# A change to a kernel

A Trainium2 kernel in Tile. Each change is traced through the code before it is run; then its result is given, and at the end why.

## The reference

~~~python
import math
import jax, jax.numpy as jnp
from jax import lax
import numpy as np
D_MODEL = 2048
BATCH = 1
SEQ = 256
DEPTH = 1
N_HEADS = 16
QK_NOPE_DIM = 128
ROPE_DIM = 64
V_HEAD_DIM = 128
Q_LORA_RANK = 512
KV_LORA_RANK = 512
MLA_WIDTH = N_HEADS * V_HEAD_DIM
CONV_WIDTH = D_MODEL
CONV_K = 3
ROPE_THETA = 10000.0
RMS_EPS = 1e-6
BLOCK_Q = 128
IN_SPLIT = [
    Q_LORA_RANK,
    KV_LORA_RANK,
    ROPE_DIM,
    MLA_WIDTH,
    CONV_WIDTH,
    CONV_WIDTH,
    CONV_WIDTH,
    CONV_WIDTH,
    D_MODEL,
    D_MODEL,
]
IN_TOTAL = sum(IN_SPLIT)
kernel_name = "hybrid_mla_shortconv_gated_merge"
def _rmsnorm(x, g):
    xf = x.astype(jnp.float32)
    r = lax.rsqrt(jnp.mean(xf * xf, axis=-1, keepdims=True) + RMS_EPS)
    return (xf * r * g.astype(jnp.float32)).astype(x.dtype)
def _rope_tables(positions):
    inv_freq = ROPE_THETA ** (-jnp.arange(0, ROPE_DIM, 2, dtype=jnp.float32) / ROPE_DIM)
    ang = positions.astype(jnp.float32)[..., None] * inv_freq
    return jnp.cos(ang), jnp.sin(ang)
def _apply_rope(x, cos, sin):
    xf = x.astype(jnp.float32)
    x1, x2 = jnp.split(xf, 2, axis=-1)
    out = jnp.concatenate([x1 * cos - x2 * sin, x1 * sin + x2 * cos], axis=-1)
    return out.astype(x.dtype)
def _causal_mla_attention(q_nope, q_rope, k_nope, k_rope, v):
    b, s, h, _ = q_nope.shape
    nb = s // BLOCK_Q
    scale = 1.0 / math.sqrt(QK_NOPE_DIM + ROPE_DIM)
    qn_blocks = q_nope.reshape(b, nb, BLOCK_Q, h, QK_NOPE_DIM).transpose(1, 0, 2, 3, 4)
    qr_blocks = q_rope.reshape(b, nb, BLOCK_Q, h, ROPE_DIM).transpose(1, 0, 2, 3, 4)
    key_pos = jnp.arange(s, dtype=jnp.int32)
    def one_block(args):
        qn, qr, blk = args
        sc = (jnp.einsum('bqhd,bkhd->bhqk', qn, k_nope)
              + jnp.einsum('bqhr,bkr->bhqk', qr, k_rope)).astype(jnp.float32) * scale
        q_pos = blk * BLOCK_Q + jnp.arange(BLOCK_Q, dtype=jnp.int32)
        mask = key_pos[None, :] <= q_pos[:, None]
        sc = jnp.where(mask[None, None], sc, -jnp.inf)
        p = jax.nn.softmax(sc, axis=-1).astype(v.dtype)
        return jnp.einsum('bhqk,bkhd->bqhd', p, v)
    out = lax.map(one_block, (qn_blocks, qr_blocks, jnp.arange(nb, dtype=jnp.int32)))
    return out.transpose(1, 0, 2, 3, 4).reshape(b, s, h, V_HEAD_DIM)
def setup_inputs(seed: int = 0) -> dict:
    key = jax.random.key(seed)
    ks = jax.random.split(key, 16)
    f32 = jnp.float32
    def w(k, shape, fan_in):
        return jax.random.normal(k, shape, f32) * (fan_in ** -0.5)
    def gain(k, n):
        return 1.0 + 0.02 * jax.random.normal(k, (n,), f32)
    x = jax.random.normal(ks[0], (BATCH, SEQ, D_MODEL), f32)
    start = jax.random.randint(ks[1], (BATCH, 1), 0, 1024, dtype=jnp.int32)
    positions = start + jnp.arange(SEQ, dtype=jnp.int32)[None, :]
    return {
        "x": x,
        "positions": positions,
        "pre_norm_g": gain(ks[2], D_MODEL),
        "w_in": w(ks[3], (D_MODEL, IN_TOTAL), D_MODEL),
        "q_a_norm_g": gain(ks[4], Q_LORA_RANK),
        "w_q_b": w(ks[5], (Q_LORA_RANK, N_HEADS * (QK_NOPE_DIM + ROPE_DIM)), Q_LORA_RANK),
        "kv_a_norm_g": gain(ks[6], KV_LORA_RANK),
        "w_kv_b": w(ks[7], (KV_LORA_RANK, N_HEADS * (QK_NOPE_DIM + V_HEAD_DIM)), KV_LORA_RANK),
        "conv_w": w(ks[8], (CONV_K, CONV_WIDTH), CONV_K),
        "w_o_mla": w(ks[9], (MLA_WIDTH, D_MODEL), MLA_WIDTH),
        "w_o_conv": w(ks[10], (CONV_WIDTH, D_MODEL), CONV_WIDTH),
        "w_out": w(ks[11], (D_MODEL, D_MODEL), D_MODEL),
        "post_norm_g": gain(ks[12], D_MODEL),
    }
def reference(x, positions, pre_norm_g, w_in, q_a_norm_g, w_q_b, kv_a_norm_g, w_kv_b,
              conv_w, w_o_mla, w_o_conv, w_out, post_norm_g):
    b, s, _ = x.shape
    cos, sin = _rope_tables(positions)
    for _layer in range(DEPTH):
        h = _rmsnorm(x, pre_norm_g)
        proj = jnp.einsum('bsd,de->bse', h, w_in)
        cuts = [int(c) for c in np.cumsum(IN_SPLIT)[:-1]]
        (q_a, c_kv, k_rope, z_mla, c_in, b_gate, c_gate, z_conv,
         g_mla, g_conv) = jnp.split(proj, cuts, axis=-1)
        q = jnp.einsum('bsr,re->bse', _rmsnorm(q_a, q_a_norm_g), w_q_b)
        q = q.reshape(b, s, N_HEADS, QK_NOPE_DIM + ROPE_DIM)
        q_nope, q_rope = q[..., :QK_NOPE_DIM], q[..., QK_NOPE_DIM:]
        kv = jnp.einsum('bsr,re->bse', _rmsnorm(c_kv, kv_a_norm_g), w_kv_b)
        kv = kv.reshape(b, s, N_HEADS, QK_NOPE_DIM + V_HEAD_DIM)
        k_nope, v = kv[..., :QK_NOPE_DIM], kv[..., QK_NOPE_DIM:]
        q_rope = _apply_rope(q_rope, cos[:, :, None, :], sin[:, :, None, :])
        k_rope = _apply_rope(k_rope, cos, sin)
        attn = _causal_mla_attention(q_nope, q_rope, k_nope, k_rope, v)
        attn = attn.reshape(b, s, MLA_WIDTH) * jax.nn.silu(z_mla)
        y_mla = jnp.einsum('bse,ed->bsd', attn, w_o_mla)
        u = c_gate * c_in
        u_pad = jnp.pad(u, ((0, 0), (CONV_K - 1, 0), (0, 0)))
        conv = sum(conv_w[k] * u_pad[:, k:k + s] for k in range(CONV_K))
        y_conv = jnp.einsum('bse,ed->bsd', b_gate * conv * jax.nn.silu(z_conv), w_o_conv)
        merged = jax.nn.sigmoid(g_mla) * y_mla + jax.nn.sigmoid(g_conv) * y_conv
        out = jnp.einsum('bsd,de->bse', merged, w_out)
        x = x + _rmsnorm(out, post_norm_g)
    return x
_drawn_inputs = setup_inputs
def setup_inputs(seed=0):
    import zlib
    import numpy as np
    out = dict(_drawn_inputs(seed))
    spreads = {}
    factors = {'q_a_norm_g': 8.0, 'kv_a_norm_g': 8.0, 'post_norm_g': 4.103}
    for name, (base, spread) in spreads.items():
        noise = np.random.default_rng([zlib.crc32(name.encode()), seed]).standard_normal(out[name].shape)
        drawn = base * np.exp(spread * noise) if base else spread * noise
        out[name] = __import__('jax').numpy.asarray(drawn.astype(out[name].dtype))
    for name, factor in factors.items():
        out[name] = (out[name] * factor).astype(out[name].dtype)
    return out
~~~

## The kernel

This version passes the check below. Parts that the changes do not touch are left out, as marked.

~~~python
import math
from contextlib import ExitStack
import numpy as np
import concourse.bass as bass
import concourse.tile as tile
from concourse import mybir
from concourse._compat import with_exitstack
from concourse.masks import make_causal_mask, make_identity
F32 = mybir.dt.float32
F32R = mybir.dt.float32r
I32 = mybir.dt.int32
AF = mybir.ActivationFunctionType
ALU = mybir.AluOpType
PSUM = bass.MemoryType.PSUM
P = 128
S = 256
NT = S // P
D = 2048
KD = D // P
H = 16
# ... lines 21 to 23 left out
R = 512
# ... lines 25 to 27 left out
HV = 4
# ... lines 29 to 32 left out
UNIT = 2048
LINE = 32
HALF = UNIT // 2
SQ = S // 4
XW = S + R
PV = {}
# ... lines 39 to 53 left out
    for _ in range(n):
# ... lines 55 to 65 left out
def tile_layer(ctx: ExitStack, tc: tile.TileContext, xw, w0, xb, x, pos, pvec, post_g, wc, wz, wcv, wkr, wqk, wqr, wv, cwr, wsq, xf, out):
# ... lines 67 to 69 left out
    const = ctx.enter_context(tc.tile_pool(name="const", bufs=1))
# ... lines 71 to 77 left out
    wpool = ctx.enter_context(tc.tile_pool(name="wpool", bufs=1))
# ... lines 79 to 81 left out
    def add(ap, width=UNIT):
# ... lines 83 to 94 left out
    order = []
# ... lines 96 to 104 left out
        elif i in ("a", "r", "v"):
# ... lines 106 to 118 left out
    def load_raw(i):
# ... lines 120 to 125 left out
        elif i in (1, 2):
            pieces = [(j * XW, (j + 1) * XW, xb[2 * i - 1 + j]) for j in range(2)]
        elif i in u_first:
# ... lines 129 to 140 left out
    def split_unit(i):
        t, w = raws.pop(i), plan[i][1]
        parts = []
        if i == u_kr:
            t = t[:, :w].rearrange("p (k c) -> p k c", k=KD)
            for h in range(2):
                both = wpool.tile([P, HALF], F32R, name=f"whi{i}_{h}", tag="whi", bufs=5)
                both = both[:, :].rearrange("p (k j c) -> p k j c", k=KD // 2, j=2)
                ks = slice(h * KD // 2, (h + 1) * KD // 2)
                split_act(both[:, :, 0], both[:, :, 1], t[:, ks])
                parts.append(both.rearrange("p k j c -> p k (j c)"))
            splits[i] = parts
# ... lines 153 to 162 left out
        for h in range(0, w, HALF):
            n = min(HALF, w - h)
            if u_out[3, 0] <= i < u_out[3, 3]:
                both = spool.tile([P, 2, HALF], F32R, name=f"whl{i}_{h}", tag=LAST[len(last_parts)], bufs=1)
                last_parts.append(both)
                hi, lo = both[:, 0, :], both[:, 1, :]
            else:
                hi = wpool.tile([P, HALF], F32R, name=f"whi{i}_{h}", tag="whi", bufs=5)
                lo = wpool.tile([P, HALF], F32R, name=f"wlo{i}_{h}", tag="wlo", bufs=5)
            split_act(hi[:, :n], lo[:, :n], t[:, h : h + n], i in (u_head[0][1], *u_first, *u_d[0][2][:2]), i in (u_grp["r", 0], u_grp["v", 0], u_head[0][0]))
            parts.append((hi, lo))
        splits[i] = parts
# ... lines 175 to 187 left out
    def pieces(parts):
        def piece(j, n):
            o = j * n
            h, o = o // HALF, o % HALF
            return parts[h][0][:, o : o + n], parts[h][1][:, o : o + n]
# ... lines 193 to 200 left out
    def products(items, **kw):
        for ps, (ah, al), (bh, _), first, _ in items:
            matmul(ps, ah, bh, start=first, stop=False, **kw)
            matmul(ps, al, bh, start=False, stop=False, **kw)
        for ps, (ah, _), (_, bl), _, last in items:
            matmul(ps, ah, bl, start=False, stop=last, **kw)
    def first_parts(blocks):
        for ps, w, both, first, _ in blocks:
            matmul(ps[:, :], w[0], both, start=first, stop=False)
    def second_parts(blocks):
        for ps, w, both, _, last in blocks:
            matmul(ps[:, :S], w[1], both[:, :S], start=False, stop=last)
    def split_act(hi, lo, src, keep=False, later=False):
        a = nc.scalar.activation(hi, src, AF.Copy)
        b = nc.vector.tensor_tensor(lo, src, hi.bitcast(F32), op=ALU.subtract)
        if keep:
            tc.keep_in_program_order(a)
        if keep or later:
            tc.keep_in_program_order(b)
    pv = const.tile([P, -(-PV_N // LINE) * LINE + S], F32, name="pv")
    nc.scalar.dma_start(out=pv[:, :], in_=pvec)
    x_first = pv[:, -(-PV_N // LINE) * LINE :]
    def col(name, k=0):
        o, _ = PV[name]
        return pv[:, o + k : o + k + 1]
    const.tile([P, P], F32, name="place")
    mhalf = const.tile([P, 1], F32, name="mhalf")
    nc.gpsimd.memset(mhalf[:, :], -0.5)
    hpi = const.tile([P, 1], F32, name="hpi")
    nc.gpsimd.memset(hpi[:, :], math.pi / 2)
    warm = const.tile([P, 1], F32, name="warm")
    nc.scalar.activation(warm[:, :], mhalf[:, :], AF.Sigmoid)
    idle = bank("idle", tag="st", bufs=1)
    one = nc.const_aps.tensor(1.0, [P, P], F32)
# ... lines 235 to 242 stand in the diff
    r_col, r_sq = r_both[:, :NT], r_both[:, NT : 2 * NT]
    main = ctx.enter_context(ExitStack())
    hp = main.enter_context(tc.tile_pool(name="hp", bufs=1, reuse_waits="tile"))
    def both_tile(n, i):
        return hp.tile([P, 4, 2 * S], F32R, name=f"{n}_both{i}", tag=f"both{i}", bufs=1)
    class Both:
        def __init__(self, n):
            self.tiles = [both_tile(n, i) for i in range(4)]
        def __getitem__(self, key):
            p, k, s = key
            return self.tiles[k // 4][p, k % 4, s]
    x_both = Both("x")
    fstack = ctx.enter_context(ExitStack())
    fp = fstack.enter_context(tc.tile_pool(name="fp", bufs=1, side="right"))
    at_f = fp.tile([P, H, S], F32, name="at_f")
    cv_f = fp.tile([P, KD, S], F32, name="cv_f")
    bstack = ctx.enter_context(ExitStack())
    bp = bstack.enter_context(tc.tile_pool(name="bp", bufs=1, side="right"))
    estack = main.enter_context(ExitStack())
    early_pool = estack.enter_context(tc.tile_pool(name="early_pool", bufs=1))
    lstack = ctx.enter_context(ExitStack())
# ... lines 264 to 269 stand in the diff
    for o in (0, 2 * P):
        make_causal_mask(nc, mask[:, o : o + P], mask_val=MASKED)
    lat_f = {n: at_f[:, 4 * i : 4 * i + 4, :].rearrange("p (t k) s -> p t (k s)", t=NT) for i, n in enumerate(("qa", "ckv"))}
    kr_f, kr_g = at_f[:, 8, :], at_f[:, 9, :]
    x_tok = cv_f[:, :, :].rearrange("p (t k) s -> p t (k s)", t=NT)
    n = 2 * XW // S
    for i, area in enumerate((cv_f[:, :n, :], cv_f[:, n : 2 * n, :], at_f[:, H - n :, :])):
        early[u_qa[3 + i]] = area.rearrange("p k s -> p (k s)")
    def temp(name, shape=(P, S), dt=F32, bufs=2, tag=None):
        tag, n = tag or name.rstrip("0123456789_"), shape[-1]
        if n % LINE == 0:
            return bp.tile(list(shape), dt, name=name, tag=tag, bufs=bufs)
        return bp.tile([P, -(-n // LINE) * LINE], dt, name=name, tag=tag, bufs=bufs)[:, :n]
    def turned(src, via, n, far=None, queue=nc.gpsimd):
        via = via[:, : P * n]
        v = via.rearrange("p (q k x) -> p q k x", q=4, k=n)
        nc.vector.transpose(v.rearrange("p q k x -> p k q x"), src)
        if far is None:
            far = dram.tile([P, P * n], F32, name="far", tag=f"far{n}", bufs=4)[:, :]
        def go():
            f = far.rearrange("(q y) (i m) -> i y q m", q=4, i=4)
            for i in range(4):
                m = via[32 * i : 32 * i + 32, :].rearrange("y (q m) -> y q m", q=4)
                tc.keep_in_program_order(queue.dma_start(out=f[i], in_=m))
        def come(dst):
            tc.keep_in_program_order(queue.dma_start(out=dst, in_=far))
        return go, come
# ... lines 297 to 300 left out
    def split_scaled(dst, src, k):
        if k < 3:
            a = nc.vector.tensor_scalar(dst[:, k, :S], src, col("pre_g", k), None, op0=ALU.mult)
# ... lines 304 to 306 left out
        tc.keep_in_program_order(
            nc.vector.scalar_tensor_tensor(
                dst[:, k, S:], src, col("pre_g", k), dst[:, k, :S].bitcast(F32), op0=ALU.mult, op1=ALU.subtract
            )
        )
    def squares(name, chunks):
        ss = temp(f"ss_{name}", (P, NT), tag="rms_s")
        for t, (src, junk) in enumerate(chunks):
# ... lines 315 to 322 left out
    def input_norm():
        ss = squares("x", [(x_tok[:, t, :], x_tok[:, t, :]) for t in range(NT)])
        v = temp("v_x", (P, NT), tag="rms_v")
        nc.vector.tensor_scalar(v[:, :], ss[:, :], 1.0 / D, EPS, op0=ALU.mult, op1=ALU.add)
        inverse_root(r_col[:, :], v[:, :])
        nc.vector.tensor_tensor(r_sq[:, :], r_col[:, :], r_col[:, :], op=ALU.mult)
        rt = temp("r_turned", (P, LINE), bufs=1)
        temp("pad_n", (P, S - LINE), bufs=1)
# ... lines 331 to 340 left out
    def whole(dst, ps):
        t = temp("half")
        nc.scalar.activation(t[:, :], ps[:, S:], AF.Copy)
        nc.vector.tensor_tensor(dst, ps[:, :S], t[:, :], op=ALU.add)
    def rows(dst):
        tc.keep_in_program_order(nc.vector.tensor_tensor(dst, dst, r_x[:, :], op=ALU.mult))
    for n, shape, bufs in (("qn_hi", (P, HG, S), 1), ("qn_lo", (P, HG, S), 1), ("kn", (P, 2, HG, S), 1), ("qr", (P, HG, S), 2)):
        for i in range(bufs):
            temp(f"{n}_place{i}", shape, F32R, bufs, tag=n)
    for n in ("rp_a", "rp_b"):
        temp(f"{n}_place", bufs=1, tag=n)
    tables_pi = temp("ta_i", (P, SQ), I32, 1)
    def tables():
        pi = tables_pi
        y, n1, n2, r = (temp(f"ta_{n}", (P, SQ), bufs=1) for n in "ymnr")
        def scale(*a, **kw):
            tc.keep_in_program_order(nc.gpsimd.tensor_scalar(*a, **kw))
        def minus(*a):
            tc.keep_in_program_order(nc.gpsimd.tensor_tensor(*a, op=ALU.subtract))
        tc.keep_in_program_order(nc.gpsimd.tensor_copy(y[:, :], pi[:, :]))
        scale(r[:, :], y[:, :], col("freq"), None, op0=ALU.mult)
        def less(r, n, c):
            scale(y[:, :], n[:, :], c, None, op0=ALU.mult)
# ... lines 364 to 366 left out
        scale(y[:, :], r[:, :], inv, None, op0=ALU.mult)
        scale(n1[:, :], y[:, :], big, big, op0=ALU.add, op1=ALU.subtract)
        minus(n2[:, :], y[:, :], n1[:, :])
        scale(n2[:, :], n2[:, :], small, small, op0=ALU.add, op1=ALU.subtract)
        for w, c in TERMS:
            less(r, (n1, n2)[w], c)
        scale(n1[:, :], r[:, :], inv, small, op0=ALU.mult, op1=ALU.add)
        scale(n1[:, :], n1[:, :], small, None, op0=ALU.subtract)
# ... lines 375 to 397 left out
    def rope(src, dst, keep=False):
# ... lines 399 to 414 left out
    def latent_norm(name, pss, then=None):
# ... lines 416 to 425 left out
        for t in range(NT):
            nc.scalar.activation(f[:, t, :], pss[t][:, :], AF.Copy, scale=r[:, t : t + 1])
            go, _ = turned(f[:, t, :], temp("cw", (P, 512), bufs=2), 4, far[:, t * R : (t + 1) * R], nc.sync)
# ... lines 429 to 476 left out
    def pair(name, shape, bufs=1):
# ... lines 478 to 552 left out
    def softmax(h, sc, wide_sc, behind):
# ... lines 554 to 566 left out
        nb = temp("nb", (P, NT))
# ... lines 568 to 570 left out
        nc.vector.tensor_scalar(nb[:, :], mx[:, :], -SCALE, None, op0=ALU.mult)
# ... lines 572 to 578 left out
        for t in range(NT):
            o = slice(t * P, (2 * t + 1) * P)
            nc.vector.tensor_scalar(p[:, o], p[:, o], rs[:, t : t + 1], None, op0=ALU.mult)
        go, come = turned(p[:, :], temp("via", (P, 3 * P), bufs=1), 3)
        go()
        return p, lambda: come(p[:, :])
    def turn(p):
        pt = temp("pt", (P, 2, 3 * P), F32R, 1)
# ... lines 587 to 589 left out
    def values(h, pt):
# ... lines 591 to 594 left out
        both = o[:, :].rearrange("p (i q) -> p i q", i=2)
        mm = matmul
        mm(both, vv[0][:, 0, vs], pt[:, :, :S], start=True, stop=False)
# ... lines 598 to 600 left out
        mm(both[:, :, P:], vv[0][:, 1, vs], pt[:, :, S:], start=False, stop=True)
        at = at_t[:, h // HV, :, :].rearrange("p t (i k x) -> p t i k x", i=4, k=HV)[:, :, :, j, :]
        f = temp("f")
        whole(f[:, :], o)
        nc.vector.tensor_tensor(at, f[:, :].rearrange("p (t i x) -> p t i x", t=NT, i=4), at, op=ALU.mult)
# ... lines 606 to 611 left out
    far_at, far_cv, far_m = (
        [dram.tile([P, NT * 512], F32, name=f"far_{n}{g}") for g in range(4)] for n in ("at", "cv", "m")
# ... lines 614 to 621 left out
    def gates(v, i):
        if i == 0:
            z_ps["now"] = [bank(f"z{v}_{t}") for t in range(NT)]
        quarter(z_ps["now"], take(u_gate[v][i]), i)
    def gates_done(v):
        for t in range(NT):
            ps, g, r = z_ps["now"][t], at_t[:, v, t, :], r_col[:, t : t + 1]
            nc.scalar.activation(g, ps[:, :], AF.Sigmoid, scale=r)
            now = nc.vector.scalar_tensor_tensor(g, ps[:, :], r, g, op0=ALU.mult, op1=ALU.mult)
            if v == 0:
                tc.keep_in_program_order(now)
    def gates_turn(v, t):
        g = at_t[:, v, t, :]
        go, come = turned(g, temp("cw", (P, 512), bufs=2), 4)
        go()
        return lambda: come(g)
    cv_t = cv_f[:, :, :].rearrange("p (j t k) s -> p j t (k s)", j=4, t=NT)
    cv_ps = {}
    def channels(h, i):
        if i == 0:
            cv_ps["now"] = [bank(f"cv{h}_{t}", tag="cv", bufs=2) for t in range(NT)]
        quarter(cv_ps["now"], take(u_head[h][i]), i)
        if h == H - 2 and i in (0, 2):
            u = u_first[i // 2]
            tc.keep_in_program_order(nc.sync.dma_start(out=early[u][:, :], in_=plan[u][0]))
        if i == 3:
            if h == H - 1:
# ... lines 649 to 653 left out
    def channels_done(j, n):
        for t in range(NT):
            ps, r = cv_ps["now"][t], r_col[:, t : t + 1]
            w, u = cv_w[:, t, :], cv_t[:, j, t, :]
            if n == 0:
                nc.scalar.activation(u, ps[:, :], AF.Copy, scale=r)
            elif n == 1:
                nc.vector.scalar_tensor_tensor(u, ps[:, :], r, u, op0=ALU.mult, op1=ALU.mult)
            elif n == 2:
                nc.scalar.activation(w, ps[:, :], AF.Copy, scale=r)
            else:
                g = temp("cg", (P, 512), bufs=1)
                nc.scalar.activation(g[:, :], ps[:, :], AF.Sigmoid, scale=r)
                nc.vector.scalar_tensor_tensor(g[:, :], ps[:, :], r, g[:, :], op0=ALU.mult, op1=ALU.mult)
                nc.vector.tensor_tensor(w, w, g[:, :], op=ALU.mult)
    def channels_join(j, t):
        u, w = cv_t[:, j, t, :], cv_w[:, t, :]
        nc.vector.tensor_tensor(u, u, w, op=ALU.mult)
        via = temp("cw", (P, 512), bufs=2) if t else temp("mv2", (P, 512), bufs=1, tag="mv2x")
# ... lines 673 to 705 stand in the diff
    FORMS = ("11", "5", "6", "7", "22", "3", "12")
    far_form = {n: dram.tile([P, KH * 2 * P], F32, name=f"far_form{n}") for n in FORMS}
# ... lines 708 to 714 stand in the diff
                    nc.sync.dma_start(
                        out=area[:, i], in_=xf[i][:, c * kq * S : (c + 1) * kq * S].rearrange("p (k s) -> p k s", k=kq)
                    )
                )
            yield
            yield
            for i in range(2):
                for k in range(kq):
                    x = area[:, i, k, :]
                    nc.scalar.activation(x, x, AF.Copy, scale=col("pre_g", KH * i + kq * c + k))
            x = area[:, :, :, :].rearrange("p i k s -> p (i k) s")
            nc.vector.tensor_tensor(x, x, r_x[:, :].unsqueeze(1).to_broadcast([P, 2 * kq, S]), op=ALU.mult)
# ... lines 727 to 737 stand in the diff
                    nc.vector.tensor_tensor(lo, src, hi.bitcast(F32), op=ALU.subtract)
                else:
                    nc.vector.scalar_tensor_tensor(lo, src, sign, hi.bitcast(F32), op0=ALU.mult, op1=ALU.subtract)
                w = kq * 2 * P
                return lambda: tc.keep_in_program_order(
                    nc.sync.dma_start(
                        out=far_form[n][:, c * w : (c + 1) * w], in_=f[:, :, :, :].rearrange("p k j c -> p (k j c)").bitcast(F32)
                    )
# ... lines 746 to 753 stand in the diff
                if following:
                    tt(*following)
                yield
                go()
        while True:
            yield
    form, sums = {}, {}
    def bring_form(n):
        tc.keep_in_program_order(
            nc.sync.dma_start(
                out=form[n][:, :, :, :].rearrange("p k j c -> p (k j c)").bitcast(F32), in_=far_form[n][:, :]
# ... lines 765 to 767 left out
    tap, coming, ps_by_head = None, [], {}
    def arrive():
        coming.pop(0)()
    def score(h, later=False):
        made_here = scores(h)
        def rest():
            ps_by_head[h], come = made_here(later)
            coming.append(come)
        return rest if later else rest()
    def turned_unit(far, both, first, tag=None, queue=nc.sync):
        box = []
        def load():
            name = f"turned_{both.name}{first}"
# ... lines 781 to 784 left out
            for i, f in enumerate(far):
                tc.keep_in_program_order(queue.dma_start(out=t[:, i * 1024 : (i + 1) * 1024], in_=f[:, :]))
            box.append(t)
        def split(i):
            def go(keep=False):
                for t in range(NT):
                    o = i * 1024 + t * 512
                    split_turned(box[0][:, o : o + 512], both[first + i], t, keep)
            return go
        return [[load if i == 0 else None, split(i), None, None] for i in range(len(far))]
    def split_turned(src, both, t, keep=False):
        ts, lo = slice(t * P, (t + 1) * P), slice(t * P + S, (t + 1) * P + S)
        split_act(quarters(both[:, :, ts]), quarters(both[:, :, lo]), by_rows(src, 4), keep)
# ... lines 798 to 804 left out
            return list.__getitem__(self, i)
    at_b, cv_b = (Late(n, lambda i, n=n: both_tile(n, i)) for n in ("at", "cv"))
    at_u = [u for a, b in ((0, 2), (2, 3), (3, 4)) for u in turned_unit(far_at[a:b], at_b, a)]
    cv_u = [u for a, b in ((0, 2), (2, 4)) for u in turned_unit(far_cv[a:b], cv_b, a)]
    for h in range(H):
        v, at = divmod(h, HV)
# ... lines 811 to 820 stand in the diff
                if v == 0 and i == 0:
                    ckv_come()
                elif v == 0 and i == 1:
                    key_rope()
                elif v == 0 and i == 2:
                    latent_split("qa", qa, "q_g")
                elif v and i == 0:
                    arrive()
                elif v and i == 1:
                    pt = turn(ps_by_head.pop(h - 1))
                elif v and i == 2:
                    o = values(h - 1, pt)
                    next(o)
# ... lines 834 to 836 left out
                elif v and i == 3:
                    next(tap)
# ... lines 839 to 843 left out
        if h == 0:
            ahead(u_grp["r", 0])
            for i in first:
                finish_all(make(*i))
        if at == 2:
            score(h)
# ... lines 850 to 856 stand in the diff
        if at in (1, 3) and h < H - 1:
            arrive()
        if at == 0:
            coming.append(gates_turn(v, 0))
        channels(h, 1)
        if at == 0:
            arrive()
            coming.append(gates_turn(v, 1))
        else:
# ... lines 866 to 872 stand in the diff
        if h < H - 2:
            next(form_steps)
# ... lines 875 to 883 stand in the diff
        if at:
            steps.append(values(h - 1, pt))
        for g in steps:
            next(g)
        if not at:
            arrive()
            if v:
                coming.append(channels_join(v - 1, 0))
        ahead_by_one = at in (0, 2) and h < H - 2
        if ahead_by_one:
            rest = score(h + 1, later=True)
        finish_all(*steps[::-1])
        if h == H - 1:
# ... lines 897 to 900 left out
        if at == 2 and h < H - 2:
            next(tap)
        while len(coming) > ahead_by_one and h < H - 1:
            arrive()
        if h == H - 1:
# ... lines 906 to 920 stand in the diff
    wides = right.enter_context(tc.tile_pool(name="wides", bufs=1, side="right", reuse_waits="tile"))
    spool = right.enter_context(tc.tile_pool(name="spool", bufs=1, side="right", reuse_waits="tile"))
    LAST = ("f5", "f6", "rb0", "rc0", "rc1", "rb1")
    last_parts = []
    def form_tile(pool, n):
# ... lines 926 to 932 left out
    form["5"] = form_tile(spool, "5")
    first_sums("rb")
    for n in ("3", "12"):
        form[n] = form_tile(spool, n)
    first_sums("rc")
    for n in ("6", "7", "22"):
        form[n] = form_tile(spool, n)
    def wide(name, tag, bufs=1):
        return wides.tile([P, 512], F32, name=name, tag=tag, bufs=bufs)
    kept = {}
    def keep(key, t):
        kept[key] = dram.tile([P, 512], F32, name="kept_" + "_".join(map(str, key)))
        tc.keep_in_program_order(nc.sync.dma_start(out=kept[key][:, :], in_=t[:, :]))
    def again(key, t):
        tc.keep_in_program_order(nc.gpsimd.dma_start(out=t[:, :], in_=kept[key][:, :]))
    seq, pending, now = [], {}, [0]
    def later(n, fn):
        pending.setdefault(now[0] + n, []).append(fn)
    def unit(load=None, split=None, mm=None, after=None):
        seq.append([load, split, mm, after])
    def plain(i, pss, both, kk, after=None):
# ... lines 954 to 962 left out
        def mm(w):
            if kk == 0:
                pss.extend(bank(f"sq{i}_{t}") for t in range(NT))
            products([
                (
                    pss[t][:, :], [both(k)[:, o + t * P : o + (t + 1) * P] for o in (0, S)], w(k - 4 * kk, 512),
# ... lines 969 to 973 left out
    def block(c, n, both, afters, last):
        pss = []
        out = []
        for kk in range(4):
            plain(u_d[c][n][kk], pss, both, kk, (lambda: last(pss)) if kk == 3 else afters.get(kk))
            out.append(seq.pop())
# ... lines 980 to 985 left out
    def branch_block(c, both, n, combine):
        sums_of[n, c] = []
        def last(pss):
            for t in range(NT):
                sums_of[n, c].append(pss[t])
                meet((n, c), t, combine)
        return block(c, n, lambda k: both[k // 4][:, k % 4, :], {}, last)
    def weigh(nc_, t):
# ... lines 994 to 1005 stand in the diff
        if (c, t) not in fetched:
            fetch()
# ... lines 1008 to 1015 stand in the diff
        banks, raw, res = {}, {}, {}
        def load(b, k, tag):
            def go():
                t = sums.pop((tag, k % 2)) if (tag, k % 2) in sums else sum_tile(f"b{i}_{b}_{k}", tag, k % 2)
                tc.keep_in_program_order(nc.sync.dma_start(out=t[:, :], in_=wsq[n, c + b, k]))
                raw[b, k] = t
            return go
        def add_by_transfer(dst, b, k):
            tc.keep_in_program_order(nc.gpsimd.dma_start(out=dst[:, :], in_=wsq[n, c + b, k], accum_op=ALU.add))
        def split(name, u, src, plus, then):
            def go():
# ... lines 1027 to 1030 left out
                if plus:
                    nc.vector.tensor_tensor(t[:, :], t[:, :], raw[plus][:, :], op=ALU.add)
                out = []
                for h in range(2):
                    hi = wpool.tile([P, HALF], F32R, name=f"shi{i}_{name}{u}_{h}", tag="whi", bufs=5)
                    lo = wpool.tile([P, HALF], F32R, name=f"slo{i}_{name}{u}_{h}", tag="wlo", bufs=5)
                    split_act(hi[:, :], lo[:, :], t[:, h * HALF : (h + 1) * HALF])
                    out.append((hi, lo))
# ... lines 1039 to 1041 left out
            return go
        def mm(b, f, u, first, last):
            tag, bufs = {"X": ("st", 1), "Z": ("cv", 2), "Y": ("o", 1)}[b]
            def go(w):
                if first and u == 0:
                    banks[b] = bank(f"s{b}{i}", tag=tag, bufs=bufs)
                products(
                    [
                        (
                            banks[b][:, :], (form[f][:, k, 0, :], form[f][:, k, 1, :]), w(k - 4 * u, 512),
# ... lines 1052 to 1057 left out
            return go
        def gate_tile(name):
            return wide(f"s{name}{i}", "abcd"[("abcd".index(name) - i) % 4])
# ... lines 1061 to 1063 left out
        def plus(name, b):
            nc.vector.tensor_tensor(res[name][:, :], res[name][:, :], banks[b][:, :], op=ALU.add)
# ... lines 1066 to 1070 left out
        def done_c():
            copy("c", "X")
            later(1, lambda: plus("c", "Z"))
            later(2, lambda: gate("c", 1, 1, -1.0))
# ... lines 1075 to 1077 left out
        def done_z():
            plus("b", "Z")
            later(1, lambda: gate("b", 1, 0, -1.0))
        def done_y():
            plus("a", "Y")
            later(1, lambda: gate("a", 0, 0, 1.0))
        by_transfer = i % 2 == 1
        items = [
# ... lines 1086 to 1088 left out
            ("V7", (1, 0), None, None, "7", "X", False, False, done_c),
# ... lines 1090 to 1094 left out
        for name, (nb, k), p, then, f, b, first, last, after in items:
# ... lines 1096 to 1105 left out
    ORDER = ("Q1", "V5", "V6", "V7", "V3", "V4", "Q2")
# ... lines 1107 to 1113 left out
    s0, s1, s2, s3 = (paired(i, *a) for i, a in enumerate(((0, 0, weigh), (0, 2, weigh), (1, 0, merge), (1, 2, merge))))
    M_TAGS = ("f7", "f3", "f22", "f12")
    m_b = Late("m", lambda i: spool.tile([P, 4, 2 * S], F32R, name=f"m_both{i}", tag=M_TAGS[i], bufs=1))
    m_load = [turned_unit(far_m[a:b], m_b, a, tag, nc.gpsimd) for a, b, tag in ((0, 2, "rc0"), (2, 3, "rc1"), (3, 4, "rb1"))]
    interleave(s0, {
        "Q1": p[0][:2], "V5": at_u[2:3] + p[0][2:3] + at_u[3:] + p[0][3:],
        "V6": p[1][:1], "V7": p[1][1:2], "V3": p[1][2:3], "V4": p[1][3:],
    })
    interleave(s1, {"Q1": p[2][:2], "V5": p[2][2:], "V7": p[3][:1], "V3": p[3][1:2], "V4": p[3][2:3], "Q2": p[3][3:]})
    interleave(s2, {
        "Q1": cv_u[:1] + v[0][:1] + cv_u[1:2] + v[0][1:2], "V5": cv_u[2:3] + v[0][2:3] + cv_u[3:] + v[0][3:], "V7": v[1][:1], "V3": v[1][1:2], "V4": v[1][2:3], "Q2": v[1][3:],
    })
    interleave(s3, {"Q1": v[2][:2], "V5": v[2][2:], "V7": v[3][:1], "V3": v[3][1:2]})
    seq.extend(v[3][2:])
# ... lines 1128 to 1141 stand in the diff
        area = spool.tile([P, UNIT], F32, name="m3_area", tag="f6", bufs=1)
        for t in range(NT):
            fetched[3, t] = area[:, 512 * t : 512 * (t + 1)]
            again(("m", 3, t), fetched[3, t])
    also(s3["V7"][1], last_fetches)
    done["end"] = len(plan)
    pos = {id(u): i for i, u in enumerate(seq)}
# ... lines 1149 to 1151 left out
    for i, u in enumerate(raw_units):
        loads.append((at_split(u), at_split(raw_units[i - 3]) + 1 if i > 2 else -1, u[0]))
    for i in range(len(raw_units), len(raw_units) + 3):
        loads.append((len(seq) + i, at_split(raw_units[i - 3]) + 1, lambda: (load_raw(done["raw"]), done.update(raw=done["raw"] + 1))))
    sets = (s0, s1, s2, s3)
    AHEAD = 8
    for i, q in enumerate(sets):
        for name, b, k, tag, freed in (
            ("Q1", 0, 0, "rt", "V4"), ("V5", 1, 0, "rb", "Q2"), ("V6", 1, 2, "rc", "V3"),
            ("Q2" if i % 2 else "V4", 0, 2, "rb", "V7"),
        ):
            for u in range(2):
# ... lines 1164 to 1166 left out
                by = q if freed == "V7" else sets[i - 1] if i else None
                free = max(at_split(by[freed][u]) + 1, need - AHEAD) if by else -1
                loads.append((min(need, at_split(q["V5"][1]) + 1) if free < 0 else need, free, q["load"](b, k + u, tag)))
    for name, n in (("V5", "5"), ("V6", "6"), ("V7", "7"), ("V3", "3"), ("V4", "22"), ("Q2", "12")):
        need = pos[id(s0[name][0])]
        loads.append((need - 1, need - AHEAD, lambda n=n: bring_form(n)))
# ... lines 1173 to 1193 left out
            seq[j][3]()
    for n in sorted(pending):
        for fn in pending.pop(n):
            fn()
    for l in loads:
# ... lines 1199 to 1204 stand in the diff
            (
                pss[t][:, :], [m_b[kk][:, k4, o + t * P : o + (t + 1) * P] for o in (0, S)], w(k4, 512),
                kk == 0 and k4 == 0, kk == 3 and k4 == 3,
            )
            for t in ts for k4 in range(4)
        ])
    pss = [[bank(f"out{c}_{t}") for t in range(NT)] for c in range(2)]
    for i, (c, kk) in enumerate(out_order[:4]):
# ... lines 1213 to 1215 left out
        elif i == 2:
            m_load[1][0][1]()
        out_products(pss[c], w, kk)
    main.close()
    op = ctx.enter_context(tc.tile_pool(name="op", bufs=1))
# ... lines 1221 to 1224 left out
    def out_block(c, t, ps):
        cs = slice(512 * c, 512 * c + 512)
        junk = op.tile([P, 512], F32, name=f"junk{c}_{t}", tag="junk", bufs=2)
# ... lines 1228 to 1230 left out
        og_now = nc.vector.tensor_tensor(og[:, t, cs], ps[:, :], gb[:, cs], op=ALU.mult)
# ... lines 1232 to 1239 left out
    def normed(t, a, b, rr):
        cs = slice(a, b)
        r = nc.vector.scalar_tensor_tensor(
            og[:, t, cs], og[:, t, cs], rr[:, 0:1], xr[:, t, cs], op0=ALU.mult, op1=ALU.add
# ... lines 1244 to 1246 left out
        tc.keep_in_program_order(nc.sync.dma_start(out=out[t * P : (t + 1) * P, a:b], in_=src))
# ... lines 1248 to 1252 left out
    def finish_by_two(t, ps):
        fins = [bank(f"fin{i}", tag=tag, bufs=1)[:, :S] for i, tag in enumerate(("st", "o"))]
        cuts = [(512 + S * i, 512 + S * (i + 1)) for i in range(2)]
        for fin, (a, b) in zip(fins, cuts):
# ... lines 1257 to 1261 left out
        for i, (fin, (a, b)) in enumerate(zip(fins, cuts)):
# ... lines 1263 to 1268 left out
        tc.keep_in_program_order(nc.vector.tensor_tensor(og[:, t, cs], ps[:, :], gb[:, cs], op=ALU.mult))
# ... lines 1270 to 1272 left out
    for i, (c, kk) in enumerate(out_order[4:6]):
# ... lines 1274 to 1277 left out
    tc.keep_in_program_order(nc.sync.dma_start(out=xr[:, :, :], in_=x))
    for c in range(3):
        if c == 2:
            pss.append([bank(f"out{c}_{t}") for t in range(NT)])
# ... lines 1282 to 1286 left out
    nc.vector.tensor_scalar(part[:, :], part[:, :], 1.0 / D, EPS, op0=ALU.mult, op1=ALU.add)
    pss = [bank(f"out3_{t}") for t in range(NT)]
    for t in range(NT):
        for kk in range(4):
            if t == 0:
                last.append(take(u_out[3, kk]))
# ... lines 1293 to 1302 left out
def kernel(x, positions, pre_norm_g, w_in, q_a_norm_g, w_q_b, kv_a_norm_g, w_kv_b,
# ... lines 1304 to 1360 left out
    for name, a in arrays.items():
        ins[f"{name}_dram"] = a
        args.append(
            nc.dram_tensor(f"{name}_dram", a.shape, mybir.dt.from_np(a.dtype), kind="ExternalInput").ap()
        )
    args.append(nc.dram_tensor("out_dram", (S, D), F32, kind="ExternalOutput").ap())
# ... lines 1367 to 1370 left out
~~~

## The check

Each version is built for the chip and then run in the instruction-level simulator with its race detector on. The run must end, and the outputs must be finite and agree with the reference within bounds. A version can fail by a data race, a semaphore race, a deadlock, NaN or inf, wrong values, a read of memory that it has not written, or a refusal by the build. The simulator fills memory that was never written with NaN and refuses most reads of bytes that still belong to an earlier tile. Tile gives a tile its slot at its first write; tiles of one tag take their slots in the order in which the code first writes them, while other ready work may be reordered; a deadlock over slots is found when the kernel is built. The race detector takes semaphore waits and drains, with what follows from them, as order. Queue order serves between TensorE's matmuls and transposes, except in the row-tile case below; on another engine it does not order a compute instruction's write after an earlier compute instruction's read, whatever the distance. It also counts as data races, when nothing orders them, two engines on one PSUM bank and 32-partition quadrant, reads included; two matmuls from different row tiles of one tiling mode into one bank and quadrant; and two Pool instructions in which different Q7 cores both read or both write the same 16 partitions, the cores being counted from each operand's start partition. A wait on an engine's compute instruction covers its earlier compute instructions. Most reads of SBUF or PSUM bytes last written under another tensor's name are refused, padding included.

## Change 1, to the kernel above

~~~diff
--- before.py
+++ after.py
@@ -235,8 +235,6 @@
     for _ in range(8):
         matmul(idle[:, :P], one, one, start=True, stop=True)
     const.tile([P, LINE - 8 + 112 + P], F32, name="const_pad")
-    cos_t = const.tile([P, S], F32, name="cos_t")
-    sin_t = const.tile([P, S], F32, name="sin_t")
     r_x = const.tile([P, S], F32, name="r_x")
     r_both = const.tile([P, LINE], F32, name="r_both")
     nc.gpsimd.memset(r_both[:, :], 0.0)
@@ -264,6 +262,8 @@
     lp = lstack.enter_context(tc.tile_pool(name="lp", bufs=1, side="right"))
     qa = lp.tile([P, KR, 2 * S], F32R, name="qa")
     ckv = lp.tile([P, KR, 2 * S], F32R, name="ckv")
+    cos_t = bp.tile([P, S], F32, name="cos_t")
+    sin_t = bp.tile([P, S], F32, name="sin_t")
     kr = bp.tile([P, 2, S], F32R, name="kr")
     mask = bp.tile([P, 3 * P], F32, name="mask")
     nc.gpsimd.memset(mask[:, :], 0.0)
@@ -673,33 +673,39 @@
         go, _ = turned(u, via, 4, far_cv[j][:, 512 * t : 512 * (t + 1)])
         go()
         return lambda: None
-    def taps(j, t):
-        u, parts = cv_t[:, j, t, :], []
+    def taps(j, ts, tiles=None):
         def bring(dst, src):
             tc.keep_in_program_order(nc.gpsimd.dma_start(out=dst, in_=src))
-        for d in (1, 2):
-            m = temp(f"mv{d}", (P, 512), bufs=1, tag=f"mv{d}x")
-            if t:
-                bring(m[:d, :], cv_t[P - d :, j, 0, :])
-            else:
-                tc.keep_in_program_order(nc.gpsimd.memset(m[:d, :], 0.0))
-            bring(m[d:, :], u[: P - d, :])
-            parts.append(m[:, :])
         def tap(d):
             cw = temp("cw", (P, 512), bufs=2)
             bring(cw[:, :], cwr[2 - d : 3 - d, 512 * j : 512 * (j + 1)].to_broadcast([P, 512]))
             return cw
         def join(dst, a, b, op):
             tc.keep_in_program_order(nc.vector.tensor_tensor(dst, a, b, op=op))
+        both = []
+        for i, t in enumerate(ts):
+            u, parts = cv_t[:, j, t, :], []
+            for d in (1, 2):
+                m = tiles and tiles[i]
+                m = m[d - 1] if m else temp(f"mv{d}", (P, 512), bufs=1, tag=f"mv{d}x")
+                if t:
+                    bring(m[:d, :], cv_t[P - d :, j, 0, :])
+                else:
+                    tc.keep_in_program_order(nc.gpsimd.memset(m[:d, :], 0.0))
+                bring(m[d:, :], u[: P - d, :])
+                parts.append(m[:, :])
+            both.append((u, parts))
         cws = [tap(d) for d in (1, 2)]
         yield
-        for a, cw in zip(parts, cws):
-            join(a, a, cw[:, :], ALU.mult)
-        join(parts[0], parts[0], parts[1], ALU.add)
+        for u, parts in both:
+            for a, cw in zip(parts, cws):
+                join(a, a, cw[:, :], ALU.mult)
+            join(parts[0], parts[0], parts[1], ALU.add)
         cw = tap(0)
         yield
-        join(u, u, cw[:, :], ALU.mult)
-        join(u, u, parts[0], ALU.add)
+        for u, parts in both:
+            join(u, u, cw[:, :], ALU.mult)
+            join(u, u, parts[0], ALU.add)
         yield
     cv_w = bp.tile([P, NT, 512], F32, name="cv_w")
     KH = KD // 2
@@ -708,7 +714,7 @@
     def make_forms():
         kq = 2
         area = early_pool.tile([P, 2, kq, S], F32, name="x_area")
-        sums_4 = [early_pool.tile([P, kq, P], F32, name=f"form_sum{i}") for i in range(4)]
+        sums_2 = [early_pool.tile([P, kq, P], F32, name=f"form_sum{i}") for i in range(2)]
         for c in range(KH // kq):
             for i in range(2):
                 tc.keep_in_program_order(
@@ -727,11 +733,11 @@
             yield
             a11, a21 = area[:, 0, :, :P], area[:, 0, :, P:]
             a12, a22 = area[:, 1, :, :P], area[:, 1, :, P:]
-            u, w, f7, f3 = (f[:, :, :] for f in sums_4)
+            u, w = (f[:, :, :] for f in sums_2)
             def tt(o, a, b, op):
                 nc.vector.tensor_tensor(o, a, b, op=op)
             def part(n, src, sign=1.0):
-                f = early_pool.tile([P, kq, 2, P], F32R, name=f"form{n}_{c}", tag="form", bufs=2)
+                f = early_pool.tile([P, kq, 2, P], F32R, name=f"form{n}_{c}", tag="form", bufs=3)
                 hi, lo = f[:, :, 0, :], f[:, :, 1, :]
                 nc.scalar.activation(hi, src, AF.Copy, scale=sign)
                 if sign == 1.0:
@@ -746,8 +752,8 @@
                 )
             todo = (
                 ("11", a11, 1.0, None), ("22", a22, 1.0, None), ("12", a12, 1.0, (u, a22, a21, ALU.subtract)),
-                ("5", u, 1.0, (w, u, a11, ALU.add)), ("6", w, -1.0, (f7, a11, a21, ALU.subtract)),
-                ("7", f7, 1.0, (f3, w, a12, ALU.subtract)), ("3", f3, 1.0, None),
+                ("5", u, 1.0, (w, u, a11, ALU.add)), ("6", w, -1.0, (u, a11, a21, ALU.subtract)),
+                ("7", u, 1.0, (w, w, a12, ALU.subtract)), ("3", w, 1.0, None),
             )
             for n, src, sign, following in todo:
                 go = part(n, src, sign)
@@ -811,10 +817,14 @@
         if h == H - 2:
             estack.close()
             lstack.close()
+            mstack = ctx.enter_context(ExitStack())
             fleft = main.enter_context(tc.tile_pool(name="fleft", bufs=1, reuse_waits="tile"))
             form["11"] = fleft.tile([P, KH, 2, P], F32R, name="form_11", tag="f11", bufs=1)
             for u in range(2):
                 early[u_first[u]] = sums["rt", u] = fleft.tile([P, UNIT], F32, name=f"first_rt{u}", tag=f"rt{u}", bufs=1)
+            mvp = mstack.enter_context(tc.tile_pool(name="mvp", bufs=1))
+            tap = taps(3, (1, 0), [[mvp.tile([P, 512], F32, name=f"mv_{d}") for d in (1, 2)], None])
+            next(tap)
         if at == 0:
             for i in range(4):
                 gates(v, i)
@@ -850,7 +860,7 @@
         channels(h, 0)
         if h < H - 2:
             next(form_steps)
-        if v and at == 0 or h >= H - 2:
+        if v and at == 0 or h == H - 1:
             next(tap)
         if h == 0:
             score(h)
@@ -866,7 +876,7 @@
             pt = turn(ps_by_head.pop(h - 1))
         if h == H - 2:
             score(h + 1)
-        if at == 2 or h == H - 1:
+        if at == 2:
             next(tap)
         if at == 2:
             arrive()
@@ -875,9 +885,6 @@
         channels(h, 2)
         if h < H - 2:
             next(form_steps)
-        elif h == H - 2:
-            tap = taps(3, 0)
-            next(tap)
         if h == H - 1:
             bring_form("11")
         steps = [make(*i, *([at == 3] if i[0] == "a" else [])) for i in made[h]]
@@ -906,15 +913,16 @@
             finish_all(values(h, pt))
         if at == 3:
             coming.append(channels_join(v, 1))
-        if at == 1:
-            tap = taps(v, 1)
+        if at == 1 and h < H - 3:
+            tap = taps(v, (1,))
             next(tap)
         elif at == 3 and h + 1 < H:
-            tap = taps(v, 0)
+            tap = taps(v, (0,))
             next(tap)
     coming.append(channels_join(3, 0))
     while coming:
         arrive()
+    mstack.close()
     bstack.close()
     fstack.close()
     right = ctx.enter_context(ExitStack())
@@ -994,12 +1002,12 @@
         n, c = nc_
         g = gate_of[n, c, t]
         nc.vector.tensor_tensor(g[:, :], sums_of[n, c][t][:, :], g[:, :], op=ALU.mult)
-        later(1, lambda: keep(("m", c, t), g))
+        later(4, lambda: keep(("m", c, t), g))
     fetched, wanted = {}, []
     def fetch():
         if wanted:
             c, t = wanted.pop(0)
-            fetched[c, t] = wide(f"m{c}_{t}", "y", 2)
+            fetched[c, t] = wide(f"m{c}_{t}", "y", 3)
             again(("m", c, t), fetched[c, t])
     def merge(nc_, t):
         n, c = nc_
@@ -1008,8 +1016,8 @@
         g, m = gate_of[n, c, t], fetched.pop((c, t))
         nc.vector.tensor_tensor(g[:, :], sums_of[n, c][t][:, :], g[:, :], op=ALU.mult)
         nc.vector.tensor_tensor(m[:, :], m[:, :], g[:, :], op=ALU.add)
-        go, _ = turned(m[:, :], g[:, :], 4, far_m[c][:, 512 * t : 512 * (t + 1)], nc.sync)
-        later(1, go)
+        go, _ = turned(m[:, :], g[:, :], 4, far_m[c][:, 512 * t : 512 * (t + 1)], nc.gpsimd if c > 1 else nc.sync)
+        later(0 if c > 1 else 4, go)
         later(1, fetch)
     sums_of, gate_of = {}, {}
     def paired(i, n, c, combine):
@@ -1128,14 +1136,13 @@
     def also(u, fn):
         old = u[3]
         u[3] = lambda: (old and old(), fn())
-    for u, m in ((s3["V7"][1], 0), (v[3][3], 1)):
-        also(u, m_load[m][0][0])
+    also(s3["V7"][1], m_load[0][0][0])
     also(s3["V4"][0], m_load[0][0][1])
     also(s3["V4"][1], m_load[0][1][1])
     def first_fetches(order):
         wanted.extend(order)
-        fetch()
-        fetch()
+        for _ in range(min(3, len(order))):
+            fetch()
     also(s2["V6"][1], lambda: first_fetches([(0, 1), (0, 0), (1, 0), (1, 1)]))
     also(s3["V6"][1], lambda: first_fetches([(2, 1), (2, 0)]))
     def last_fetches():
@@ -1199,6 +1206,7 @@
         l[2]()
     assert not pending
     assert not wanted and not fetched
+    m_load[1][0][0]()
     last_m = m_load[2][0]
     def out_products(pss, w, kk, ts=range(NT)):
         products([
~~~

### Trace

1. Hunks in order.
 - `cos_t`, `sin_t` (1 KiB per partition each) move from `const` to `bp`.
 - `taps` takes a tuple `ts` and optional tiles. Tags: `mv1x`, `mv2x`, `cw`.
 - `sums_4` becomes `sums_2`; tag `form` goes from 2 to 3 bufs; the `todo` operands change.
 - At h = 14 a pool `mvp` opens and `taps(3, (1, 0), ...)` starts; the `next(tap)` sites and the creation conditions change.
 - `mstack.close()` is added.
 - `keep` goes from `later(1)` to `later(4)`; `y` goes from 2 to 3 bufs.
 - In `merge`, `go` moves queue and delay by c.
 - `first_fetches` takes up to three; `m_load[1]`'s load moves behind the flush.

2. The tables. Could anyone use `cos_t` before its new line or after `bp` ends? The closures `tables` and `rope` are both defined below the new line, and heads run before `bstack.close()`. Their bodies are partly left out, but the names and shapes are unchanged, so the same instructions write and read them. `kr` is already taken from `bp` after `lp` opens, at the very next line. Closed.

3. Forms with two sums. Each trip runs `part`, then `following`, then yields, then `go()`.
 - "12" leads to u = a22 − a21.
 - "5" reads u, then w = u + a11.
 - "6" reads w with sign −1, then u = a11 − a21, after "5" has read u in code.
 - "7" reads u, then w = w − a12, which is the old `f3`.
 - "3" reads w.
 
 The overwrite of u follows both of its readers (part "5" and the w sum), and w is overwritten after part "6". Tile makes a wait for each write after a read. `tt(w, w, a12)` is an exact in-place elementwise form in fp32, and each `go` copies `f`, not u or w. The values are the old ones.

4. Trips of `tap`. Does the generator run out or fall short?
 - For v = 0..2 at `at == 1`: created with `(1,)` and step 1; at `at == 2` two `next` calls. Three in all.
 - `at == 3`: created with `(0,)`; in the next head, `i == 3` and `v and at == 0` give the other two.
 - h = 12 consumes `taps(2, (0,))`. At h = 13 nothing is created and nothing asked.
 - h = 14: step 1 at the top, step 2 at `if at == 2`; the final `at == 2 and h < H - 2` is false.
 - h = 15: step 3 after `channels(h, 0)`; the later site no longer fires.
 
 Three yields, three calls, so no StopIteration.

5. Is u of group 3 ready at the top of h = 14? `channels_done` with n = 0 and n = 1 makes u at heads 12 and 13; n = 2 and 3 touch only `cv_w`. Step 1 copies from `cv_t[..., 0, :]` and `cv_t[..., 1, :]`; u is overwritten only in step 3, for both t, so the t = 1 copy of rows P−d of t = 0 sees the raw u. `channels_join(3, 1)` comes at the end of h = 15 and `(3, 0)` after the loop, both behind step 3. Values hold.

6. Tiles of the pair. For i = 0, `m` is the `mvp` pair and `m[d - 1]` picks one; for i = 1, `None` falls to `temp`. Rows [0, d) come from a DMA or a memset and rows [d, 128) from a DMA, so all 128 rows are written under that name before the join. The `mvp` tiles come from a list with separate names, as the `form_sum` tiles do, which were all live at once.
 
 Tag `cw`, 2 bufs: step 1 takes both and step 2 reads both before `tap(0)` asks for a third. Up to h = 14's step 2 no `gates_turn` or `channels_join` is called, since those are at `at` 0 and 3. Tag `mv2x`: h = 12's `channels_join(2, 0)` issues its `go` at once; the join for (3, 0) comes after step 2's last read. No slot cycle.

7. Space at h = 14. Early phase: const −2 KiB, `bp` +2 KiB, sums −2 KiB, `form` +2 KiB; net zero. Closing frees `early_pool` = 4096 + 2048 + 6144 = 12288 bytes and `lp` = 2 × 4 × 512 × 4 = 16384 (KR = 512/128), 28672 in all. `fleft` takes 8192 + 16384 = 24576 and `mvp` 4096, 28672. It fits on what was just freed, to the byte at worst. Later, `y` adds 2048 and const gave 2048, with `mvp` closed first. `mvp` sits above `fleft` and closes before `main`, so the stack order holds.

8. `mvp` over bytes of `early_pool` or `lp`: could its gpsimd DMA wait on something later? Both pools are closed in code first, and here every accessor is earlier. No cycle is visible.

9. `keep` at +4. Could a gate tile's tag be rewritten in code before its `keep`? The tags rotate by i; the next set's first printed write is `done_c` behind V7. Between the former set's Q2 and that V7 stand Q1, V5 and V6, two units each, plus four interleaved units: about ten, against 1 or 2 for gating plus 4. The same count covers `go` with c ≤ 1, which also precedes `m_load[0]` at s3's V7. `again` needs `kept[key]`: keys (0, ·) and (1, ·) are stored around s0's end and fetched in s2; (2, ·) come from s1 and are fetched in s3. Closed, with part of the gating in left-out lines.

10. `later(0, go)` for c > 1. The step loop is left out, so `pending[now]` may already have been popped. A stale key is then still in `sorted(pending)` at the final flush and runs there. Could merge itself run inside the flush and leave a key, tripping `assert not pending`? Merge always adds `later(1, fetch)`, whose key would be stale there too, before and after the change; so a run that met this would have failed already. `m_load[1][0][0]()` now stands after the flush, so far_m[2] is written in code before its read, whatever the loop does. The s3 gate tiles have no successor to block.

11. Gpsimd DMA for the turned pieces is a plain fp32 copy between SBUF and DRAM, legal there; the four `m` blocks lead with 32 partitions. The read of `far_m` on that queue is a Tile dependency, hence a semaphore wait, which the Trainium skill's DMA page requires because one queue does not order data.

12. Three `y` slots: (0,1), (0,0), (1,0) are fetched, and the fourth comes by a merge's `later(1, fetch)`, after that merge's last read of its `m`. For s3, `min(3, 2)` fetches both entries and `last_fetches` covers (3, t).

13. Weighing. No fault follows from the printed lines. The riskiest new access is the delayed `go` on `far_m[2]` against its load, closed by `m_load[1][0][0]()` behind the flush; next is the exact 28672-byte fit. The forecast is that it passes.

Verdict before the run: it passes the check (chance of passing: 82 in 100).

### Result

The version passed the check. It also gave the right result on a Trainium2 chip.

## Why change 1 passed

A near version produced NaN or inf:

~~~text
NonfiniteError: far_m2_650 has 65536 nan elements, 50%
~~~

From that version to this one:

~~~diff
--- before.py
+++ after.py
@@ -1017,6 +1017,6 @@
         nc.vector.tensor_tensor(g[:, :], sums_of[n, c][t][:, :], g[:, :], op=ALU.mult)
         nc.vector.tensor_tensor(m[:, :], m[:, :], g[:, :], op=ALU.add)
-        go, _ = turned(m[:, :], g[:, :], 4, far_m[c][:, 512 * t : 512 * (t + 1)], nc.gpsimd if c == 3 else nc.sync)
-        later(0 if c == 3 else 4 if c < 2 else 3, go)
+        go, _ = turned(m[:, :], g[:, :], 4, far_m[c][:, 512 * t : 512 * (t + 1)], nc.gpsimd if c > 1 else nc.sync)
+        later(0 if c > 1 else 4, go)
         later(1, fetch)
     sums_of, gate_of = {}, {}
@@ -1137,6 +1137,5 @@
         old = u[3]
         u[3] = lambda: (old and old(), fn())
-    for u, m in ((s3["V7"][1], 0), (v[3][3], 1)):
-        also(u, m_load[m][0][0])
+    also(s3["V7"][1], m_load[0][0][0])
     also(s3["V4"][0], m_load[0][0][1])
     also(s3["V4"][1], m_load[0][1][1])
@@ -1208,4 +1207,5 @@
     assert not pending
     assert not wanted and not fetched
+    m_load[1][0][0]()
     last_m = m_load[2][0]
     def out_products(pss, w, kk, ts=range(NT)):
~~~

The easiest break was the order, in code, between the `turned` stores into `far_m[2]` and the load that reads them. Tile derives dependencies from the order in which the code issues accesses, so a load issued before its store gets no wait for it.

`far_m[2]` is `[P, NT*512]`, 131072 elements. Each `t` stores its own 512 columns, 65536 elements. The near version issued the c = 2 `go` with `later(3, ...)` while the load still hung on `v[3][3]`, the last listed unit. Its message, 65536 NaN and 50% of `far_m2`, fits exactly one `t` stored before the read and the other not. Which `t`, and the unit at which each merge ran, the message does not say; the step loop is left out.

Here `m_load[1][0][0]()` stands after the loop over `sorted(pending)` and `assert not pending`. Every deferred `go` has therefore been issued, whatever its delay, and Tile makes the load wait for the stores. `later(0 if c > 1 else 4, go)` also shortens the delay asked for the c = 2 stores (whether they are then issued earlier depends on the left-out step loop), but the moved load alone suffices for order. `far_m[0]` and `far_m[1]`, whose `go` is at 4, are still loaded at `s3["V7"][1]`. In the kernel before the change `later(1, go)` kept the stores ahead of the load at `v[3][3]`.

The trace in hindsight. Step 10 decided it: the load moved behind the flush, so `far_m[2]` is written in code before it is read; the near run confirms that this order was the live risk. One count is false. Step 9 says "plus four interleaved units: about ten": that holds before the V7 of s1; before the V7 of s3 there are five, with `v[1][3:]` behind the former `Q2`, so eleven; and s2 takes four units in `Q1` and four in `V5`, with `p[3][3:]` behind the former `Q2` nine, so fifteen. The count up to V7 only grows. The pass settles the 28672-byte fit and the tap counts. Steps 2, 9 and 10 leaned on left-out lines, and step 7 on `KR` taken as 512/128; step 10's remark that a stale key "would have failed already" is inference, not run.

To carry over. When a deferred store through a DRAM scratch tile gets a longer delay, or the load moves, check in issue order that every store, for each `t`, precedes the load, since Tile orders only what the code has already issued.
